# A change to a kernel

A Trainium2 kernel in raw Bass. Each change is traced through the code before it is run; then its result is given, and at the end why.

## The inputs

From the reference program:

~~~python
D_MODEL = 1024
BATCH = 1
SEQ = 512
DEPTH = 2
N_MIXERS = 2
EPS = 1e-6
SSM_EXPAND = 2
SSM_D_INNER = SSM_EXPAND * D_MODEL
SSM_HEAD_DIM = 64
SSM_HEADS = SSM_D_INNER // SSM_HEAD_DIM
SSM_GROUPS = 8
SSM_HEADS_PER_GROUP = SSM_HEADS // SSM_GROUPS
SSM_STATE = 128
SSM_CONV = 4
SSM_CHUNK = 128
SSM_BC_DIM = SSM_GROUPS * SSM_STATE
SSM_CONV_DIM = SSM_D_INNER + 2 * SSM_BC_DIM
SSM_IN_DIM = SSM_D_INNER + SSM_CONV_DIM + SSM_HEADS
ATT_HEAD_DIM = 64
ATT_Q_HEADS = D_MODEL // ATT_HEAD_DIM
ATT_KV_HEADS = 4
ATT_GQA = ATT_Q_HEADS // ATT_KV_HEADS
ATT_WIDTH = ATT_Q_HEADS * ATT_HEAD_DIM
ATT_KV_WIDTH = ATT_KV_HEADS * ATT_HEAD_DIM
ATT_IN_DIM = 2 * ATT_WIDTH + 2 * ATT_KV_WIDTH
WINDOW = 128
ATT_BLOCK = 128
ROPE_THETA = 500000.0
ROPE_DIM = ATT_HEAD_DIM // 4
N_SSM_LAYERS = (DEPTH + 1) // 2
N_ATT_LAYERS = DEPTH // 2
N_META = 16
BLOCK_Q = 128
ROPE_THETA_2 = 10000.0
RMS_EPS = 1e-6
DA_HEADS = 8
DA_HEAD_DIM = 64
DSA_HEADS = 16
DSA_HEAD_DIM = 64
IDX_HEADS = 8
def setup_inputs(seed=0):
    out = dict(first_inputs(seed))
    for name, value in second_inputs(seed + 1).items():
        if name != "x":
            out[name + "_2"] = value
    return out
def setup_inputs(seed=0):
    import zlib
    import numpy as np
    out = dict(_drawn_inputs(seed))
    spreads = {}
    factors = {'att_sinks': 5.256,
     'da_norm_2': 3.997,
     'da_lambda_q1_2': 8.0,
     'da_lambda_k1_2': 3.408,
     'da_lambda_q2_2': 2.951,
     'da_subln_2': 5.237,
     'dsa_norm_2': 6.074,
     'dsa_idx_k_norm_2': 8.0,
     'ffn_norm_2': 4.202,
     'ffn_conv_b_2': 4.296}
    for name, (base, spread) in spreads.items():
        noise = np.random.default_rng([zlib.crc32(name.encode()), seed]).standard_normal(out[name].shape)
        drawn = base * np.exp(spread * noise) if base else spread * noise
        out[name] = __import__('jax').numpy.asarray(drawn.astype(out[name].dtype))
    for name, factor in factors.items():
        out[name] = (out[name] * factor).astype(out[name].dtype)
    return out
~~~

## The kernel

This version passes the check below. Parts that the changes do not touch are left out, as marked.

~~~python
import concourse.bass as bass
from concourse import mybir
from contextlib import ExitStack
import numpy as np
F32 = mybir.dt.float32
F32R = mybir.dt.float32r
BF16 = mybir.dt.bfloat16
I32 = mybir.dt.int32
ACT = mybir.ActivationFunctionType
ALU = mybir.AluOpType
AX = mybir.AxisListType
P = 128
DM = 1024
KT = DM // P
SEQ = 512
# ... lines 16 to 18 left out
NEG = -1e30
# ... lines 20 to 26 left out
FF = 2816
FT = FF // P
FK = FT // 2
TOPK = 128
TILES = [(a, min(P, T2 - a)) for a in range(0, T2, P)]
# ... lines 32 to 34 left out
V_CW = P
V_ROWS = [122, 128, 88, 88, 88, 88]
def constants():
# ... lines 38 to 51 left out
    causal = np.where(tri.T > 0, 0, NEG).astype(np.float32)
    before = np.where(np.arange(P)[None] > np.arange(P)[:, None], 0, NEG).astype(np.float32)
# ... lines 54 to 60 left out
def wait(eng, sem, value):
    if not isinstance(value, int) or value > 0:
        eng.wait_ge(sem, value)
class Steps:
    def __init__(self, sem):
        self.sem, self.per, self.base, self.k = sem, 0, 0, 0
    def begin(self, i):
        self.base, self.k = i * self.per, 0
    def mark(self, ins):
        ins.then_inc(self.sem, 1)
# ... lines 71 to 76 left out
class Stream:
    def __init__(self, iterations, units, kt, source, dmas=1):
        self.iterations, self.units, self.kt, self.source, self.dmas = iterations, units, kt, source, dmas
        self.depth = 3 if units % 3 == 0 else 2
        self.slots, self.pre = [2 * d * kt * P for d in range(self.depth)], 0
        assert iterations == 1 or units % self.depth == 0
    def after(self, i, u, d):
        u += d
        if u >= self.units:
            i, u = i + 1, u - self.units
        return None if isinstance(i, int) and i >= self.iterations else (i, u)
class Core:
    def __init__(self, nc, a, out, ctx):
        self.nc, self.a, self.out, self.ctx = nc, a, out, ctx
        sb = self.sb
# ... lines 92 to 96 left out
        self.wide, self.wide_parts = self.two_names("wide", [P, FT, T2])
# ... lines 98 to 104 left out
        self.identb = sb("identb", [P, P], BF16)
        self.maskb = sb("maskb", [P, 2 * P], BF16)
# ... lines 107 to 110 left out
        self.neglam = sb("neglam", [P, 1])
        self.drow = sb("drow", [P, 4, SSM_HEADS])
        self.dexp = sb("dexp", [P, 16])
        self.nsink = sb("nsink", [P, 16])
        self.wdt = sb("wdt", [P, KT, SSM_HEADS])
# ... lines 116 to 121 stand in the diff
        self.project_done, self.project_free, self.project_half = (self.sem("project_" + x) for x in ("done", "free", "half"))
        self.projected = self.halved = 0
        self.acc, self.sq, self.rstd = sb("norm_acc", [P, T2]), sb("norm_sq", [P, T2]), sb("norm_rstd", [P, T2])
        names = ("high", "low", "squared", "accumulated", "summed", "rstd_steps", "post_steps", "normalised")
# ... lines 126 to 131 left out
    def sb(self, name, shape, dt=F32, ctx=None):
        return (ctx or self.ctx).enter_context(self.nc.sbuf_tensor(name, shape, dt))
    def sem(self, name):
        return self.ctx.enter_context(self.nc.semaphore(name))
# ... lines 136 to 139 left out
    def part(self, st, u, low):
        at = st.slots[u % st.depth] + low * st.kt * P
        return self.parts[:, at:at + st.kt * P]
    def load(self, sp, st, i, u, refill=False):
        if refill:
            sp.wait_ge(self.w_low, st.first + st.units * (i - 1) + u + 1)
            sp.sem_inc(self.granted, 1)
# ... lines 147 to 150 left out
        st.base = list(self.loads)
        st.first = self.split
# ... lines 153 to 155 left out
    def stream(self, sp, st, nxt):
# ... lines 157 to 160 left out
        if nxt is not None:
            for u in range(nxt.units):
                over = [x for x in range(st.units) if x == u or x * st.kt < (u + 1) * nxt.kt and u * nxt.kt < (x + 1) * st.kt]
                if over:
                    sp.wait_ge(self.w_low, st.first + st.units * (st.iterations - 1) + over[-1] + 1)
# ... lines 166 to 172 left out
    def low(self, pool, st, at):
        if at is None:
            return
        i, u = at
        pool.wait_ge(self.w_high, st.first + st.units * i + u + 1)
        self.nc.gpsimd.tensor_tensor(self.part(st, u, 1), self.slot(u, st.kt), self.part(st, u, 0).bitcast(F32), ALU.subtract).then_inc(self.w_low, 1)
    def low_on_vector(self, dve, st, at):
        if at is None:
            return
        i, u = at
        dve.wait_ge(self.w_high, st.first + st.units * i + u + 1)
        self.nc.vector.tensor_tensor(self.part(st, u, 1), self.slot(u, st.kt), self.part(st, u, 0).bitcast(F32), ALU.subtract).then_inc(self.w_low, 1)
    def split_ready(self, pe, st, i, u):
        pe.wait_ge(self.w_low, st.first + st.units * i + u + 1)
# ... lines 187 to 189 left out
    def low_all(self, pool, st):
        with pool.Fori(0, st.iterations) as i:
            for u in range(st.units):
                self.low(pool, st, (i, u))
    def product(self, st, u, out, x, start=True, stop=True, before=None, tiles=None):
        hi, lo = self.part(st, u, 0), self.part(st, u, 1)
# ... lines 196 to 205 left out
class Spread:
    def __init__(self, k, kt, x, high, low):
        self.k, self.kt, self.x, self.high, self.low = k, kt, x, high, low
# ... lines 209 to 214 left out
    def dve(self, dve, f):
        k = self.k
        dve.wait_ge(k.nsem["high"], self.base["high"] + f + 1)
        k.nc.vector.tensor_tensor(self.low(f), self.x(f), self.high(f).bitcast(F32), ALU.subtract).then_inc(k.nsem["low"], 1)
    def ready(self, pe, f):
        pe.wait_ge(self.k.nsem["low"], self.base["low"] + f + 1)
# ... lines 221 to 228 left out
def setup(k, first, tables):
    nc, a, ps = k.nc, k.a, k.ps
    with ExitStack() as ctx:
        def sb(n, s, d=F32):
            return k.sb(n, s, d, ctx)
# ... lines 234 to 268 left out
        with nc.Block() as block:
            @block.sync
            def _(sp):
# ... lines 272 to 281 left out
            def _(pool):
# ... lines 283 to 289 left out
            def _(pe):
# ... lines 291 to 306 left out
            def _(act):
# ... lines 308 to 312 left out
            def _(dve):
                steps = Steps(k.sem("setup_steps"))
                def do(ins):
                    steps.mark(ins)
                    steps.settle(dve)
                do(nc.vector.memset(k.eps[:], EPS))
                nc.vector.memset(k.acc[:], 0.0).then_inc(ns["accumulated"], 1)
                for f in range(KT + 1):
# ... lines 321 to 323 left out
                    if f:
                        dve.wait_ge(ns["accumulated"], f)
                        dve.wait_ge(ns["squared"], f)
                        nc.vector.tensor_tensor(k.acc[:, 0:SEQ], k.acc[:, 0:SEQ], k.sq[:, 0:SEQ], ALU.add).then_inc(ns["accumulated"], 1)
# ... lines 328 to 336 left out
class Tables:
# ... lines 338 to 346 left out
    def act(self, act):
        nc, k = self.k.nc, self.k
        act.wait_ge(self.s_v, 1)
        nc.scalar.activation(k.drow[:, 3, :], k.drow[:, 2, :], ACT.Exp).then_inc(self.s_a, 1)
        nc.scalar.activation(self.lsum, self.lsum, ACT.Exp).then_inc(self.s_a, 1)
# ... lines 352 to 354 left out
    def dve(self, dve):
        nc, k, ang, turns = self.k.nc, self.k, self.ang, self.turns
        steps = self.steps
        def do(ins):
            steps.mark(ins)
            steps.settle(dve)
        dve.wait_ge(self.s_small, 16 * 10)
        do(nc.vector.tensor_tensor(self.lprod, self.lam[:, 0:2, :], self.lam[:, 2:4, :], ALU.mult))
        nc.vector.reduce_sum(self.lsum, self.lprod, AX.X).then_inc(self.s_v, 1)
# ... lines 364 to 380 left out
        nc.vector.tensor_scalar(turns, turns, -1.0, float(np.pi / 2), ALU.mult, ALU.add).then_inc(self.s_v, 1)
# ... lines 382 to 386 left out
class Norm:
# ... lines 388 to 400 left out
    def sum_over_partitions(self, T, bank, x, first=True, last=True):
# ... lines 402 to 405 left out
    def pe(self, pe):
        k, n, at = self.k, self.k.nsem, self.base
        pe.wait_ge(n["accumulated"], at["accumulated"])
# ... lines 409 to 420 left out
    def rms(self, act, j, T, bank, summed):
        nc, k, n, at = self.k.nc, self.k, self.k.nsem, self.base
        act.wait_ge(n["summed"], at["summed"] + summed)
        total = k.ps[:, bank, :] if T == SEQ else k.ps[:, bank:bank + 2, 0:HALF]
        nc.scalar.activation(self.view(k.sq, T), total, ACT.Ln, scale=1.0 / (self.kt * P), bias=k.eps[:]).then_inc(n["rstd_steps"], 1)
        act.wait_ge(n["rstd_steps"], at["rstd_steps"] + 2 * j + 1)
        nc.scalar.activation(k.rstd[:, 0:T], k.sq[:, 0:T], ACT.Exp, scale=-0.5).then_inc(n["rstd_steps"], 1)
    def act(self, act):
        nc, n, at = self.k.nc, self.k.nsem, self.base
# ... lines 430 to 447 left out
    def dve(self, dve):
        nc, k, n, at = self.k.nc, self.k, self.k.nsem, self.base
        dve.wait_ge(n["rstd_steps"], at["rstd_steps"] + 2)
        if self.post:
            y, gain, res, tmp, _ = self.post
# ... lines 453 to 524 left out
        def do(ins):
            steps.mark(ins)
            steps.settle(dve)
# ... lines 528 to 553 left out
def ssm(k, st, nxt, pre, tables):
    nc, ps = k.nc, k.ps
    v = nc.vector
    with ExitStack() as ctx:
        def sb(n, s, d=F32):
            return k.sb("ssm_" + n, s, d, ctx)
        u, cw, cv, zs = k.wide[:, 16:20, 0:3 + SEQ], sb("conv", [P, 4, SEQ]), sb("xbc", [P, 4, SEQ]), k.wide[:, 20:22, 0:SEQ]
# ... lines 561 to 568 left out
        sem = {x: k.sem("ssm_" + x) for x in (
            "lin_done", "lin_free", "conv", "silu", "group", "tr", "cb", "xt", "xd", "cbm", "seg", "m",
            "bt", "ebc", "dec", "cs", "y", "state", "gate")}
# ... lines 572 to 579 left out
        TR, CB, Y, S = ps[:, 2, :], ps[:, 3, :], (ps[:, 5, :], ps[:, 6, :]), ps[:, 7, :]
        def scal(q, c, r=None):
            return gs[:, q * CHUNKS + c, :] if r is None else gs[:, q * CHUNKS + c, r:r + 1]
        with nc.Block() as block:
            @block.sync
            def _(sp):
# ... lines 586 to 611 left out
            def _(pe):
                def piece(i, p):
                    k.split_ready(pe, st, i, p)
                    wait(pe, sem["lin_free"], 6 * i + p - 1)
                    first = isinstance(i, int) and i == p == 0
# ... lines 617 to 619 left out
                    wait(pe, sem["silu"], 4 * s + 4)
# ... lines 621 to 669 left out
            def _(act):
# ... lines 671 to 674 left out
                        wait(act, sem["conv"], 4 * i - 3 + p if not isinstance(i, int) or i else 0)
# ... lines 676 to 694 left out
                            act.wait_ge(sem["conv"], 4 * (i - 1) + q + 1)
                            nc.scalar.activation(cv[:, q, :], cw[:, q, :], ACT.Silu).then_inc(sem["silu"], 1)
# ... lines 697 to 719 left out
            def _(pool):
# ... lines 721 to 747 left out
            def _(dve):
                def do(ins):
                    steps.mark(ins)
                    steps.settle(dve)
                def conv(s, q):
                    tile = (2 * s, 2 * s + 1, 16 + s, 24 + s)[q]
                    dve.wait_ge(sem["lin_free"], 6 * s + q + 1)
                    wait(dve, sem["silu"], 4 * s)
                    acc = cw[:, q, :]
                    def do(ins):
                        conv_steps.mark(ins)
                        conv_steps.settle(dve)
                    do(v.tensor_scalar(acc, u[:, q, 0:SEQ], k.col(V_CW + tile), k.col(V_CB + tile), ALU.mult, ALU.add))
                    for j in range(1, 4):
                        ins = v.scalar_tensor_tensor(acc, u[:, q, j:j + SEQ], k.col(V_CW + 32 * j + tile), acc, ALU.mult, ALU.add)
# ... lines 763 to 765 left out
                            ins.then_inc(sem["conv"], 1)
                def chunk(s, c):
# ... lines 768 to 779 left out
                    for r in range(RPG):
                        ins = v.tensor_scalar(seg[:, r, :], bc[:, c, r, :], scal(1, c, r), 0.0, ALU.subtract, ALU.min)
# ... lines 782 to 844 left out
class Deferred:
# ... lines 846 to 848 left out
        self.k, self.gain, self.st, self.last, self.waiting = k, gain, st, last, waiting
        self.s_free, self.freed, self.low_on_vector = s_free, freed, low_on_vector
# ... lines 851 to 854 left out
    def low(self, dve, f):
        k, s = self.k, self.spread
        dve.wait_ge(k.nsem["high"], s.base["high"] + f + 1)
        k.nc.vector.scalar_tensor_tensor(s.low(f), k.res[:, f, :], k.col(self.gain + f), s.high(f).bitcast(F32),
                                         ALU.mult, ALU.subtract).then_inc(k.nsem["low"], 1)
# ... lines 860 to 862 left out
    def add(self, dve, f):
        k, n, at = self.k, self.k.nsem, self.norm.base
# ... lines 865 to 868 left out
        k, st = self.k, self.st
# ... lines 870 to 877 left out
        k, st = self.k, self.st
# ... lines 879 to 888 left out
def project(k, name, st, nxt, ksplit, x, parts, T, store, stored, pre=None, given=None, gain=None, low_on_vector=True):
# ... lines 890 to 893 left out
    s_done, s_free, s_half = k.project_done, k.project_free, k.project_half
# ... lines 895 to 907 left out
    after = None if gain is None else Deferred(k, gain, nxt, s_free, per * st.iterations + b_done, lambda dve: take(dve, st.iterations - 1, tiles - 1),
                                               nxt.pre, low_on_vector)
    with nc.Block() as block:
        @block.sync
        def _(sp):
            k.stream(sp, st, nxt)
        @block.tensor
        def _(pe):
            def step(i):
                for u in range(st.units):
                    tile, part = divmod(u, ksplit)
                    k.split_ready(pe, st, i, u)
                    for b, (c, w) in enumerate(hs):
# ... lines 921 to 923 left out
                        first = isinstance(i, int) and tile == b == 0
# ... lines 925 to 937 left out
        def _(act):
# ... lines 939 to 977 left out
        def _(dve):
# ... lines 979 to 990 left out
            def step(i):
                for t in range(tiles):
# ... lines 993 to 1010 left out
                    nc.vector.tensor_tensor(k.acc[:, 0:T], k.acc[:, 0:T], k.sq[:, 0:T], ALU.add).then_inc(n["accumulated"], 1)
# ... lines 1012 to 1020 left out
def swa(k, st, nxt, pre):
    nc, ps = k.nc, k.ps
    v = nc.vector
    with ExitStack() as ctx:
        def sb(n, s, d=F32):
            return k.sb("swa_" + n, s, d, ctx)
        raw, rop = sb("raw", [P, 3, SEQ]), sb("roped", [P, 3, SEQ])
        vT, vt, gate = sb("vT", [P, SEQ]), sb("v", [P, 4, 64]), k.wide[:, 8:16, 0:SEQ]
        t1, t2 = sb("t1", [P, SEQ]), sb("t2", [P, SEQ])
        p, pn, pt = sb("p", [P, 4, 2 * P]), sb("pn", [P, 4, 2 * P]), sb("pt", [P, 4, 2, P])
        mx, nm, den, es, rd = (sb(x, [P, 4]) for x in ("mx", "nm", "den", "es", "rd"))
        nsg = sb("nsg", [P, 4])
        sem = {x: k.sem("swa_" + x) for x in (
            "lin_done", "lin_free", "rot", "rope", "vtr", "v", "s", "nm", "exp", "es", "pn", "t", "pt", "pv", "out")}
        steps = Steps(k.sem("swa_steps"))
        S = ps[:, 2:4, :].rearrange("p b (x j) -> p (b x) j", x=2)
# ... lines 1037 to 1041 left out
        with nc.Block() as block:
            @block.sync
            def _(sp):
                k.stream(sp, st, nxt)
            @block.tensor
            def _(pe):
                def piece(i, q):
                    k.split_ready(pe, st, i, q)
                    wait(pe, sem["lin_free"], 6 * i + q - 1)
                    first = isinstance(i, int) and i == q == 0
                    k.product(st, q, ps[:, q % 2, :], k.hx(0, SEQ), before=(lambda f: pre.ready(pe, f)) if first else None).then_inc(sem["lin_done"], 1)
# ... lines 1053 to 1059 left out
                def vtr(s):
                    pe.wait_ge(sem["lin_free"], 6 * s + 2)
                    wait(pe, sem["exp"], 16 * s)
                    for t in range(4):
                        m = nc.tensor.transpose(ps[:, 2, t * P:(t + 1) * P], vT[:, t * P:(t + 1) * P], k.ident)
                    m.then_inc(sem["vtr"], 1)
                def scores(s, n):
# ... lines 1067 to 1069 left out
                    else:
                        pe.wait_ge(sem["exp"], 16 * s + 4 * n)
# ... lines 1072 to 1081 left out
                def trans(s, n):
                    pe.wait_ge(sem["pn"], 4 * s + n + 1)
# ... lines 1084 to 1125 left out
            def _(act):
                def evict(i, q):
# ... lines 1128 to 1133 left out
                    elif q == 1:
                        wait(act, sem["vtr"], i)
# ... lines 1136 to 1138 left out
                def vtok(s):
                    act.wait_ge(sem["vtr"], s + 1)
                    wait(act, sem["pv"], 4 * s)
                    nc.scalar.activation(vt[:], ps[:, 2, :].rearrange("p (t d) -> p t d", t=4)[:, :, 0:64], ACT.Copy).then_inc(sem["v"], 1)
                def exps(s, n):
                    act.wait_ge(sem["nm"], 4 * s + n + 1)
                    wait(act, sem["pn"], 4 * s + n)
                    k0 = 0 if n else P
                    for r in range(4):
                        nc.scalar.activation(p[:, r, k0:2 * P], S[:, r, k0:2 * P], ACT.Exp, bias=nm[:, r:r + 1], scale=0.125,
                                             accum_out=den[:, r:r + 1]).then_inc(sem["exp"], 1)
                    nc.scalar.activation(es[:], es[:], ACT.Exp).then_inc(sem["es"], 1)
# ... lines 1151 to 1179 left out
            def _(dve):
                def do(ins):
                    steps.mark(ins)
                    steps.settle(dve)
                def step(s):
# ... lines 1185 to 1187 left out
                    for q in range(3):
# ... lines 1189 to 1192 left out
                        v.tensor_tensor(rop[:, q, :], t1[:], t2[:], ALU.add).then_inc(sem["rope"], 1)
# ... lines 1194 to 1196 left out
                    for n in range(4):
# ... lines 1198 to 1201 left out
                        v.tensor_tensor(es[:], nm[:], nsg[:], ALU.subtract).then_inc(sem["nm"], 1)
# ... lines 1203 to 1207 left out
                        v.tensor_tensor(pn[:, :, k0:2 * P], p[:, :, k0:2 * P], rd[:].unsqueeze(2).to_broadcast([P, 4, w]),
                                        ALU.mult).then_inc(sem["pn"], 1)
# ... lines 1210 to 1219 left out
                for u in range(st.units):
                    k.low_on_vector(dve, st, st.after(0, u, st.depth))
                for s in range(KV):
                    step(s)
def pairs(k, name, st, nxt, diff, pre=None, mb=None, vall=None, head=None):
# ... lines 1225 to 1236 left out
    with ExitStack() as ctx:
        def sb(n, s, d=F32):
            return k.sb(f"{name}_{n}", s, d, ctx)
        raw = k.wide[:, 8:10, :] if diff else k.wide[:, 20:22, :]
        rop, t1, t2 = k.wide[:, 10:12, :], k.wide[:, 12:14, :], k.wide[:, 14, :]
        vT, vt = k.wide[:, 15, :], sb("v", [P, 5, P])
        maps = 1 if diff else 2
        p, pn = k.wide[:, 16:18, :], k.wide[:, 18:18 + maps, :]
        pt, mx, nm, den, rd = sb("pt", [P, maps, 512]), sb("mx", [P, 2]), sb("nm", [P, 2]), sb("den", [P, 2]), sb("rd", [P, 2])
        ptl = sb("ptl", [META, maps, META])
        osq, lnv, rstd = (k.wide[:, j, :] for j in range(19, 22)) if diff else (None,) * 3
        def head(s):
# ... lines 1249 to 1258 stand in the diff
        with nc.Block() as block:
            @block.sync
            def _(sp):
                sync_first(sp)
                k.stream(sp, st, nxt)
            @block.gpsimd
# ... lines 1265 to 1271 stand in the diff
                def piece(i, q, tiles):
                    u, b = divmod(q, 2)
                    if tiles[0] == 0:
                        k.split_ready(pe, st, i, u)
                        wait(pe, sem["lin_free"], NP * i + q - 1)
                    first = pre and isinstance(i, int) and i == q == 0
                    m = k.product(st, u, ps[:, b, 0:HALF], k.hx(b * HALF, HALF), before=(lambda f: pre.ready(pe, f)) if first else None, tiles=tiles)
                    if tiles[-1] == KT - 1:
                        m.then_inc(sem["lin_done"], 1)
# ... lines 1281 to 1287 stand in the diff
                        m = nc.tensor.matmul(ps[:, 4 - 2 * q + b, 0:HALF], k.rot2, raw[:, q, b * HALF:(b + 1) * HALF], start=True, stop=True)
                    m.then_inc(sem["rot"], 1)
                def vtr(s):
                    wait(pe, sem["o"], 5 * s)
                    wait(pe, sem["pt"], 5 * s)
                    for t, (c, n) in enumerate(TILES):
                        m = nc.tensor.transpose(ps[0:n, 6 + t // 4, (t % 4) * P:(t % 4 + 1) * P], vT[:, c:c + n], k.ident)
                    m.then_inc(sem["vtr"], 1)
                def scores(s, n):
                    c, nq = TILES[n]
# ... lines 1298 to 1318 stand in the diff
                    if n == 0:
                        pe.wait_ge(sem["v"], s + 1)
                        if diff:
# ... lines 1322 to 1333 stand in the diff
                    m.then_inc(sem["t"], 1)
                def pv(s, n):
# ... lines 1336 to 1345 stand in the diff
                            r = pt[0:w, x, b * nq:(b + 1) * nq] if b < 4 else ptl[:, x, :]
                            m = nc.tensor.matmul(O[d, 0:nq], vt[0:w, b, d], r, start=b == 0, stop=b == n)
                    m.then_inc(sem["pv"], 1)
                def squares(s):
                    pe.wait_ge(sem["osq"], s + 1)
                    for b in range(2):
                        m = nc.tensor.matmul(ps[:, 6 + b, 0:HALF], k.ones, osq[:, b * HALF:(b + 1) * HALF], start=True, stop=True)
                    m.then_inc(sem["oss"], 1)
# ... lines 1354 to 1409 left out
            def _(act):
                act_first(act)
                def evict(i, q):
# ... lines 1413 to 1418 left out
                    else:
                        wait(act, sem["vtr"], i)
                        dst = vT[:, b * HALF:(b + 1) * HALF]
                    nc.scalar.activation(dst, ps[:, b, 0:HALF], ACT.Copy).then_inc(sem["lin_free"], 1)
                def vtok(s):
# ... lines 1424 to 1429 left out
                    act.wait_ge(sem["vtr"], s + 1)
                    wait(act, sem["pv"], 5 * s)
                    nc.scalar.activation(vt[:, 0:4, :].rearrange("p t d -> p (t d)"), ps[:, 6, :], ACT.Copy)
# ... lines 1433 to 1442 stand in the diff
                    act.wait_ge(sem["t"], 5 * s + n + 1)
                    wait(act, sem["pv"], 5 * s + n)
                    if n == 4:
# ... lines 1446 to 1448 left out
                def store_o(s, n):
                    c, nq = TILES[n]
                    act.wait_ge(sem["pv"], 5 * s + n + 1)
                    nc.scalar.activation(head(s)[:, c:c + nq], O[:, 0:nq], ACT.Copy).then_inc(sem["o"], 1)
                def pieces(i, slot):
                    for j, tiles in slots[slot]:
                        if tiles[-1] == KT - 1:
                            evict(i, j)
                            if j % 2:
                                k.high(act, st, st.after(i, j // 2, st.depth))
                def take_sum(s):
                    act.wait_ge(sem["oss"], s + 1)
                    nc.scalar.activation(both(lnv), ps[:, 6:8, 0:HALF], ACT.Copy).then_inc(sem["rstd"], 1)
                def rms(s):
                    act.wait_ge(sem["rstd"], 3 * s + 1)
                    nc.scalar.activation(lnv, lnv, ACT.Ln, scale=1.0 / P, bias=k.eps[:]).then_inc(sem["rstd"], 1)
                    act.wait_ge(sem["rstd"], 3 * s + 2)
                    wait(act, sem["out"], s)
                    nc.scalar.activation(rstd, lnv, ACT.Exp, scale=-0.5).then_inc(sem["rstd"], 1)
                def squares(s):
                    act.wait_ge(sem["o"], 5 * s + 5)
                    nc.scalar.activation(osq, head(s), ACT.Square).then_inc(sem["osq"], 1)
# ... lines 1471 to 1518 left out
            def _(dve):
                dve_first(dve)
                def do(ins):
                    steps.mark(ins)
                    steps.settle(dve)
                def head_norm(s):
                    dve.wait_ge(sem["rstd"], 3 * s + 3)
                    v.scalar_tensor_tensor(head(s), head(s), k.sub8[:], rstd,
                                           ALU.mult, ALU.mult).then_inc(sem["out"], 1)
                def step(s, norm=True):
# ... lines 1529 to 1532 left out
                    dve.wait_ge(sem["cos"], 2 * s + 2)
                    for q in range(2):
                        dve.wait_ge(sem["rot"], 2 * s + q + 1)
# ... lines 1536 to 1566 stand in the diff
                    pre.dve(dve)
                for u in range(st.units if diff else 0):
                    k.low_on_vector(dve, st, st.after(0, u, st.depth))
                step(0, norm=False)
# ... lines 1571 to 1577 left out
def index(k, st, vst, nxt, pre, mb, vall, ctx):
# ... lines 1579 to 1581 left out
    def sb(n, s, d=F32):
        return k.sb("idx_" + n, s, d, ctx)
    rop, raw, t1, t2 = k.wide[:, 0:5, :], k.wide[:, 5:10, :], k.wide[:, 10, :], k.wide[:, 11, :]
    wiT, wi = k.wide[:, 16, :], sb("wi", [P, 5, NH])
    kn, lnv, rstd = (k.wide[:, j, :] for j in (12, 13, 14))
    rel, sc, m8 = k.wide[:, 5:5 + NH, :], k.wide[:, 15, :], sb("m8", [P, 8])
    s_done, s_free, s_wip, s_sq, s_ss, s_r, s_kn, s_rot, s_rope, s_s, s_rel, s_acc, s_ones = (k.sem("idx_" + x) for x in (
        "lin_done", "lin_free", "wi_product", "squares", "summed", "rstd", "kn", "rot", "rope", "scores", "relu", "acc", "m"))
# ... lines 1590 to 1603 left out
    def pe_program(pe):
        def rotate(j):
            if j == 4:
                pe.wait_ge(s_kn, 1)
            else:
                pe.wait_ge(s_free, 2 * order.index(j) + 2)
# ... lines 1610 to 1613 left out
        for j in range(st.units):
            k.split_ready(pe, st, 0, j)
            for b in range(2):
                wait(pe, s_free, 2 * j + b - 1)
                k.product(st, j, ps[:, b, 0:HALF], k.hx(b * HALF, HALF), before=(lambda f: pre.spread.ready(pe, f)) if j == b == 0 else None).then_inc(s_done, 1)
# ... lines 1619 to 1633 left out
        pe.wait_ge(s_free, 2 * st.units)
# ... lines 1635 to 1649 left out
        def scores(n):
            c, nq = TILES[n]
            N = c + nq
# ... lines 1653 to 1673 left out
    def act_program(act):
        pre.act(act)
        for j, u in enumerate(order):
            if u in (4, 5):
                act.wait_ge(s_done, 2 * j + 2)
            for b in range(2 if u < 4 else 0):
                act.wait_ge(s_done, 2 * j + b + 1)
                wait(act, s_free, 2 * j)
                nc.scalar.activation(raw[:, u, b * HALF:(b + 1) * HALF], ps[:, b, 0:HALF], ACT.Copy).then_inc(s_free, 1)
# ... lines 1683 to 1686 left out
            if j == 1:
                act.wait_ge(s_free, 4)
# ... lines 1689 to 1693 left out
            if j == 2:
                act.wait_ge(s_ss, 1)
                nc.scalar.activation(both(lnv), ps[:, 4:6, 0:HALF], ACT.Ln, scale=1.0 / P, bias=k.eps[:]).then_inc(s_r, 1)
                act.wait_ge(s_r, 1)
                nc.scalar.activation(rstd, lnv, ACT.Exp, scale=-0.5).then_inc(s_r, 1)
        act.wait_ge(s_rtok, 2)
        def store_values(j):
# ... lines 1701 to 1703 left out
            nc.scalar.activation(vall[0:META, j, 4, :], ps[0:META, 7, 0:P], ACT.Copy, scale=rtok[0:META, 4:5]).then_inc(s_vout, 1)
        def relus(n):
            c, nq = TILES[n]
            N = c + nq
            for x in range(NH):
# ... lines 1709 to 1712 left out
                nc.scalar.activation(rel[0:nq, x, 0:N], flat[:, 0:N], ACT.Relu, scale=0.125).then_inc(s_rel, 1)
# ... lines 1714 to 1728 left out
    def dve_program(dve):
        def do(ins):
            steps.mark(ins)
            steps.settle(dve)
        pre.dve(dve)
        pre.rstd_ready(dve)
        def evict(dst, j):
            for b in range(2):
                dve.wait_ge(s_free, 2 * j)
                dve.wait_ge(s_done, 2 * j + b + 1)
                v.tensor_tensor(dst[:, b * HALF:(b + 1) * HALF], ps[:, b, 0:HALF], k.rstd[:, b * HALF:(b + 1) * HALF], ALU.mult).then_inc(s_free, 1)
# ... lines 1740 to 1742 left out
        for j, u in enumerate([0, 1, 2, 3, 4]):
            if u == 4:
                dve.wait_ge(s_r, 2)
                v.scalar_tensor_tensor(raw[:, 4, :], raw[:, 4, :], k.col(V_IDX), rstd, ALU.mult, ALU.mult).then_inc(s_kn, 1)
                dve.wait_ge(s_kn, 1)
            else:
                dve.wait_ge(s_free, 2 * order.index(u) + 2)
# ... lines 1750 to 1752 left out
            v.tensor_tensor(rop[:, u, :], t1, t2, ALU.add).then_inc(s_rope, 1)
# ... lines 1754 to 1758 left out
        do(v.tensor_copy(mb[:, 0, 0:P], k.maskb[:, P:2 * P]))
        for n in range(1, 5):
            c, nq = TILES[n]
            N = c + nq
            for x in range(NH):
# ... lines 1764 to 1766 left out
                if x == 0:
                    v.tensor_scalar(sc[0:nq, 0:N], rel[0:nq, x, 0:N], w, None, ALU.mult).then_inc(s_acc, 1)
                else:
                    v.scalar_tensor_tensor(sc[0:nq, 0:N], rel[0:nq, x, 0:N], w, sc[0:nq, 0:N], ALU.mult, ALU.add).then_inc(s_acc, 1)
                dve.wait_ge(s_acc, q + 1)
            do(v.memset(sc[0:nq, 0:META], 1e30))
            do(v.scalar_tensor_tensor(sc[0:nq, c:N], k.maskf[0:nq, P:P + nq], 1e8, sc[0:nq, c:N], ALU.mult, ALU.add))
            for _ in range(TOPK // 8):
                do(v.max(m8[0:nq, :], sc[0:nq, 0:N]))
                do(v.match_replace(sc[0:nq, 0:N], m8[0:nq, :], sc[0:nq, 0:N], -3e38))
            do(v.tensor_scalar(mb[0:nq, n, 0:N], sc[0:nq, 0:N], -2e38, NEG, ALU.is_gt, ALU.mult))
        steps.end()
    return sync_program, pool_program, pe_program, act_program, dve_program
def ffn_up(k, name, l, st, nxt, pre, ctx):
    nc, ps = k.nc, k.ps
    v = nc.vector
    w0, w2 = (2 + 2 * l) * P, (3 + 2 * l) * P
    KEPT = FT - 4
    with k.nc.sbuf_tensor(name + "_hidden_plain", [P, FT, T2], F32) as plain:
        pass
# ... lines 1787 to 1825 stand in the diff
        def _(sp):
            k.stream(sp, st, nxt)
        @block.tensor
        def _(pe):
            def step(i):
# ... lines 1831 to 1837 stand in the diff
                        if head:
                            pre.norm.pe(pe)
            step(0)
            with pe.Fori(1, st.iterations) as i:
                step(i)
        @block.scalar
        def _(act):
            def step(i, start=False, split=True):
                final = isinstance(i, int) and i == last
                for x in range(4):
# ... lines 1848 to 1854 stand in the diff
                            k.high(act, nxt, (0, y))
                    tap(act, i, x)
                    if x % 2:
                        silu(act, i, x // 2)
# ... lines 1859 to 1867 left out
            for i in range(KEPT // 2, st.iterations):
                step(i, split=False)
        @block.vector
        def _(dve):
            def step(i, start=False, split=True):
                final = isinstance(i, int) and i == last
                for x in range(4):
                    if final and x == 3:
                        conv(dve, i, 2)
                        return
                    evict(dve, i, x)
                    if x:
                        conv(dve, i, x - 1)
                    elif not start:
                        conv(dve, i - 1, 3)
                    k.low_on_vector(dve, st, st.after(i, x, st.depth))
                    if final and x == 2:
                        for y in range(nxt.pre):
                            k.low_on_vector(dve, nxt, (0, y))
# ... lines 1887 to 1889 left out
                            spread.dve(dve, 2 * i - 2)
                    if x == 2:
                        out(dve, i, 0)
# ... lines 1893 to 1899 stand in the diff
            with dve.Fori(1, KEPT // 2) as i:
                step(i)
# ... lines 1902 to 1913 stand in the diff
        spread.dve(dve, KEPT), spread.dve(dve, KEPT + 1)
        conv(dve, last, 3)
        out(dve, last, 1)
        for y in range(nxt.pre, nxt.depth):
            k.low_on_vector(dve, nxt, (0, y))
        spread.dve(dve, KEPT + 2), spread.dve(dve, KEPT + 3)
    return Pending(spread, rest_act, rest_dve)
def finish(k, pre):
    nc, ps = k.nc, k.ps
    with ExitStack() as ctx:
        o = k.sb("out_tok", [P, 4, DM], F32, ctx)
        s_t, s_c, s_out = k.sem("fin_transposed"), k.sem("fin_copied"), k.sem("out_stored")
        with nc.Block() as block:
            @block.tensor
            def _(pe):
# ... lines 1929 to 1938 left out
            def _(act):
# ... lines 1940 to 1944 left out
            def _(dve):
                pre.dve(dve)
            @block.sync
            def _(sp):
                for t in range(4):
                    sp.wait_ge(s_c, t + 1)
                    sp.dma_start(k.out[0, t * P:(t + 1) * P, :], o[:, t, :]).then_inc(s_out, 16)
                sp.wait_ge(s_out, 64)
def build(nc, a, out, probe=None, dump=None):
    with ExitStack() as ctx:
# ... lines 1955 to 1981 left out
        S = {
# ... lines 1983 to 2007 left out
        def done(x):
# ... lines 2009 to 2011 left out
            with nc.Block() as block:
                @block.sync
                def _(sp):
# ... lines 2015 to 2069 left out
        with ExitStack() as own:
            mb = k.sb("mb", [P, 5, T2], BF16, own)
# ... lines 2072 to 2097 left out
~~~

## The check

Each version is built for the chip and then run in the instruction-level simulator with its race detector on. The run must end, and the outputs must be finite and agree with the reference within bounds. A version can fail by a data race, a semaphore race, a deadlock, NaN or inf, wrong values, a read of memory that it has not written, or a refusal by the build. The simulator fills memory that was never written with NaN and refuses most reads of bytes that still belong to an earlier tile.

## Change 1, to the kernel above

~~~diff
--- before.py
+++ after.py
@@ -116,6 +116,8 @@
         self.ps = ctx.enter_context(nc.psum_tensor("ps", [P, 8, 512], F32))
         self.loaded = [self.sem(f"weights_loaded{s}") for s in range(self.SLOTS)]
         self.granted = self.sem("refills_granted")
+        self.passed = self.sem("waits_passed")
+        self.up_sem = {x: self.sem("up_" + x) for x in ("done", "free", "tap", "conv", "silu", "out", "zero", "conv_middle")}
         self.w_high, self.w_low = self.sem("weights_high"), self.sem("weights_low")
         self.split = 0
         self.loads = [0] * self.SLOTS
@@ -1249,10 +1251,16 @@
             return k.wide[:, bass.ds(s, 1), :].rearrange("p a t -> p (a t)")
         sem = {x: k.sem(f"{name}_{x}") for x in (
             "lin_done", "lin_free", "cos", "rot", "rope", "v", "s", "nm", "exp", "pn", "t", "pt", "pv", "o") + (
-            ("vtr", "osq", "oss", "rstd", "out", "turn") if diff else ())}
+            ("vtr", "osq", "oss", "rstd", "out", "sheet") if diff else ())}
+        sem["masked"] = k.sem(f"{name}_masked")
         steps = Steps(k.sem(name + "_steps"))
         S = ps[:, 2:6, :].rearrange("p (c x) j -> p c (x j)", c=2)
         TP = ps[:, 6:8, :]
+        MAPS = (1, 0) if diff else (0, 1)
+        sheet = sb("causal", [P, SEQ + P], BF16) if diff else None
+        def mask(n):
+            c, nq = TILES[n]
+            return sheet[0:nq, SEQ - c:SEQ + nq] if diff else mb[0:nq, n, 0:c + nq]
         O = ps[:, 7, :] if diff else ps[:, 3, P:3 * P]
         def blocks(n):
             return [(b, *TILES[b]) for b in range(n + 1)]
@@ -1265,7 +1273,8 @@
             def _(pool):
                 pool_first(pool)
                 if not diff:
-                    k.low_all(pool, st)
+                    for at in ((0, 0), (0, 1), (1, 0)):
+                        k.low(pool, st, at)
             @block.tensor
             def _(pe):
                 pe_first(pe)
@@ -1281,7 +1290,7 @@
                 def rot(s, q):
                     if q == 0:
                         pe.wait_ge(sem["lin_free"], NP * s + NP)
-                        wait(pe, sem["exp"], 10 * s)
+                        wait(pe, sem["masked"], 10 * s)
                     elif not diff:
                         wait(pe, sem["o"], 5 * s)
                     for b in range(2):
@@ -1298,21 +1307,18 @@
                     N = c + nq
                     if n == 0:
                         pe.wait_ge(sem["rope"], 2 * s + 2)
-                    elif n < 4 or diff:
-                        pe.wait_ge(sem["exp"], 10 * s + 2 * n)
+                    else:
+                        pe.wait_ge(sem["masked"], 10 * s + 2 * n)
+                        if n == 4 and not diff:
+                            pe.wait_ge(sem["o"], 5 * s + 3)
                         if n == 4:
-                            pe.sem_inc(sem["turn"], 1)
+                            pe.sem_inc(k.passed, 1)
                     for lo, hi in ((0, min(N, 512)), (512, N)):
                         if lo >= hi:
                             continue
-                        masked = not diff or hi > c
-                        at = max(lo, c) if diff else lo
-                        for x in range(2):
+                        for x in MAPS:
                             h = slice(64 * x, 64 * x + 64)
-                            m = nc.tensor.matmul(S[0:nq, x, lo:hi], rop[h, 0, c:N], rop[h, 1, lo:hi], start=True, stop=not masked)
-                        for x in range(2 if masked else 0):
-                            mask = k.maskb[0:nq, P:P + nq] if diff else mb[0:nq, n, lo:hi]
-                            m = nc.tensor.matmul(S[0:nq, x, at:hi], k.identb[0:nq, 0:nq], mask, start=False, stop=True)
+                            m = nc.tensor.matmul(S[0:nq, x, lo:hi], rop[h, 0, c:N], rop[h, 1, lo:hi], start=True, stop=True)
                     m.then_inc(sem["s"], 1)
                 def trans(s, n):
                     _, nq = TILES[n]
@@ -1322,12 +1328,9 @@
                             wait(pe, sem["rstd"], 3 * s - 2)
                     if n < 4:
                         wait(pe, sem["pt"], 5 * s + n)
-                    if n < 4 or diff:
-                        pe.wait_ge(sem["pn"], 5 * s + n + 1)
-                    if n == 4 and diff:
-                        pe.sem_inc(sem["turn"], 1)
-                    if n == 3 and not diff:
-                        pe.wait_ge(sem["o"], 5 * s + 3)
+                    pe.wait_ge(sem["pn"], 5 * s + n + 1)
+                    if n == 4:
+                        pe.sem_inc(k.passed, 1)
                     for x in range(maps):
                         for b, a, w in blocks(n):
                             m = nc.tensor.transpose(TP[0:w, x, b * nq:(b + 1) * nq], pn[0:nq, x, a:a + w], k.ident[0:nq, 0:nq])
@@ -1336,10 +1339,8 @@
                     _, nq = TILES[n]
                     pe.wait_ge(sem["pt"], 5 * s + n + 1)
                     wait(pe, sem["o"], 5 * s + n)
-                    if n == 2 and not diff:
-                        pe.wait_ge(sem["exp"], 10 * s + 8)
                     if n == 3 and not diff:
-                        pe.wait_ge(sem["pn"], 5 * s + 5)
+                        pe.wait_ge(sem["masked"], 10 * s + 10)
                     for b, a, w in blocks(n):
                         for x in range(maps):
                             d = slice(0, P) if diff else slice(64 * x, 64 * x + 64)
@@ -1433,10 +1434,9 @@
                     nc.scalar.activation(vt[0:META, 4, :], ps[0:META, 7, 0:P], ACT.Copy).then_inc(sem["v"], 1)
                 def exps(s, n):
                     c, nq = TILES[n]
-                    act.wait_ge(sem["nm"], 5 * s + n + 1)
-                    wait(act, sem["pn"], 5 * s + n)
-                    for x in range(2):
-                        nc.scalar.activation(p[0:nq, x, 0:c + nq], S[0:nq, x, 0:c + nq], ACT.Exp, bias=nm[0:nq, x:x + 1], scale=0.125,
+                    for j, x in enumerate(MAPS):
+                        act.wait_ge(sem["nm"], 10 * s + 2 * n + j + 1)
+                        nc.scalar.activation(p[0:nq, x, 0:c + nq], p[0:nq, x, 0:c + nq], ACT.Exp, bias=nm[0:nq, x:x + 1], scale=0.125,
                                              accum_out=den[0:nq, x:x + 1]).then_inc(sem["exp"], 1)
                 def store_pt(s, n):
                     _, nq = TILES[n]
@@ -1536,31 +1536,42 @@
                         do(v.tensor_tensor(both(t2), ps[:, 4 - 2 * q:6 - 2 * q, 0:HALF], both(sin), ALU.mult))
                         v.tensor_tensor(rop[:, q, :], t1[:, q, :], t2, ALU.add).then_inc(sem["rope"], 1)
                         dve.wait_ge(sem["rope"], 2 * s + q + 1)
+                    if not diff:
+                        k.low_on_vector(dve, st, st.after(s, 1, st.depth))
                     for n, (c, nq) in enumerate(TILES):
                         N = c + nq
                         dve.wait_ge(sem["s"], 5 * s + n + 1)
-                        if diff:
-                            do(v.reduce_max(mx[0:nq, :], S[0:nq, :, 0:N], AX.X))
-                        else:
-                            for x in range(2):
-                                do(v.reduce_max(mx[0:nq, x:x + 1], S[0:nq, x, 0:N], AX.X))
-                        v.tensor_scalar(nm[0:nq, :], mx[0:nq, :], -0.125, None, ALU.mult).then_inc(sem["nm"], 1)
-                        dve.wait_ge(sem["exp"], 10 * s + 2 * n + 2)
-                        do(v.reciprocal(rd[0:nq, :], den[0:nq, :]))
-                        wait(dve, sem["t"], 5 * s + n)
-                        if diff:
-                            do(v.tensor_scalar(rd[0:nq, 1:2], rd[0:nq, 1:2], k.neglam[0:nq, :], None, ALU.mult))
-                            do(v.tensor_scalar(pn[0:nq, 0, 0:N], p[0:nq, 1, 0:N], rd[0:nq, 1:2], None, ALU.mult))
-                            v.scalar_tensor_tensor(pn[0:nq, 0, 0:N], p[0:nq, 0, 0:N], rd[0:nq, 0:1], pn[0:nq, 0, 0:N],
-                                                   ALU.mult, ALU.add).then_inc(sem["pn"], 1)
-                        else:
-                            do(v.tensor_scalar(pn[0:nq, 0, 0:N], p[0:nq, 0, 0:N], rd[0:nq, 0:1], None, ALU.mult))
-                            v.tensor_scalar(pn[0:nq, 1, 0:N], p[0:nq, 1, 0:N], rd[0:nq, 1:2], None, ALU.mult).then_inc(sem["pn"], 1)
+                        wait(dve, sem["pn"], 5 * s + n)
+                        dve.sem_inc(k.passed, 1)
+                        for j, x in enumerate(MAPS):
+                            v.tensor_tensor_reduce(p[0:nq, x, 0:N], S[0:nq, x, 0:N], mask(n), 1.0, -3e38, ALU.add, ALU.max,
+                                                   accum_out=mx[0:nq, x:x + 1]).then_inc(sem["masked"], 1)
+                            dve.wait_ge(sem["masked"], 10 * s + 2 * n + j + 1)
+                            v.tensor_scalar(nm[0:nq, x:x + 1], mx[0:nq, x:x + 1], -0.125, None, ALU.mult).then_inc(sem["nm"], 1)
+                        if not diff and n == 2:
+                            k.low_on_vector(dve, st, st.after(s + 1, 0, st.depth))
+                        for j, x in enumerate(MAPS):
+                            dve.wait_ge(sem["exp"], 10 * s + 2 * n + j + 1)
+                            do(v.reciprocal(rd[0:nq, x:x + 1], den[0:nq, x:x + 1]))
+                            if j == 0:
+                                wait(dve, sem["t"], 5 * s + n)
+                            if not diff:
+                                ins = v.tensor_scalar(pn[0:nq, x, 0:N], p[0:nq, x, 0:N], rd[0:nq, x:x + 1], None, ALU.mult)
+                            elif x:
+                                do(v.tensor_scalar(rd[0:nq, 1:2], rd[0:nq, 1:2], k.neglam[0:nq, :], None, ALU.mult))
+                                do(v.tensor_scalar(pn[0:nq, 0, 0:N], p[0:nq, 1, 0:N], rd[0:nq, 1:2], None, ALU.mult))
+                            else:
+                                ins = v.scalar_tensor_tensor(pn[0:nq, 0, 0:N], p[0:nq, 0, 0:N], rd[0:nq, 0:1], pn[0:nq, 0, 0:N], ALU.mult, ALU.add)
+                        ins.then_inc(sem["pn"], 1)
                         if diff and norm and n == 0:
                             head_norm(s - 2)
                         if diff and n in (1, 3, 4):
                             k.low_on_vector(dve, st, st.after(s + 1, n // 2, st.depth))
                     steps.end()
+                if diff:
+                    v.memset(sheet[:, 0:SEQ], 0.0).then_inc(sem["sheet"], 1)
+                    v.tensor_copy(sheet[:, SEQ:SEQ + P], k.maskb[:, P:2 * P]).then_inc(sem["sheet"], 1)
+                    dve.wait_ge(sem["sheet"], 2)
                 for u in range(st.depth if diff else 0):
                     k.low_on_vector(dve, st, (0, u))
                 if pre:
@@ -1787,39 +1798,38 @@
     hidden = k.sb(name + "_hidden", [P, FT, T2], F32R, ctx)
     cc = plain[:, KEPT:FT, :]
     u = k.sb(name + "_u", [P, 4, 2 + T2], F32, ctx)
-    s_done, s_free, s_tap, s_conv, s_silu, s_out = (k.sem(f"{name}_{x}") for x in ("done", "free", "tap", "conv", "silu", "out"))
-    first = k.sem(name + "_zero")
-    s_mid = k.sem(name + "_conv_middle")
-    last = st.iterations - 1
+    s_done, s_free, s_tap, s_conv, s_silu, s_out = (k.up_sem[x] for x in ("done", "free", "tap", "conv", "silu", "out"))
+    first, s_mid = k.up_sem["zero"], k.up_sem["conv_middle"]
+    last, past = st.iterations - 1, l * st.iterations
     def tile(x, t):
         return x[:, bass.ds(t, 1), :].rearrange("p a t -> p (a t)")
     spread = Spread(k, FT, lambda f: tile(k.wide, f), lambda f: tile(hidden, f), lambda f: tile(k.wide_parts, f))
     def tap(act, i, x):
         t = 2 * i + x // 2 + FT * (x % 2)
-        act.wait_ge(s_free, 8 * i + 2 * x + 2)
+        act.wait_ge(s_free, 8 * (i + past) + 2 * x + 2)
         nc.scalar.activation(cc[:, x, :], u[:, x, 0:T2], ACT.Identity, scale=k.col(w0 + t), bias=k.col(w2 + 2 * FT + t)).then_inc(s_tap, 1)
     def silu(act, i, y):
-        act.wait_ge(s_conv, 4 * i + 2 * y + 1)
+        act.wait_ge(s_conv, 4 * (i + past) + 2 * y + 1)
         nc.scalar.activation(cc[:, 2 * y, :], cc[:, 2 * y, :], ACT.Silu).then_inc(s_silu, 1)
     def high(act, i, y):
-        act.wait_ge(s_out, 2 * i + y + 1)
+        act.wait_ge(s_out, 2 * (i + past) + y + 1)
         spread.act(act, 2 * i + y)
     def evict(dve, i, x):
         for b in range(2):
-            dve.wait_ge(s_done, 8 * i + 2 * x + b + 1)
+            dve.wait_ge(s_done, 8 * (i + past) + 2 * x + b + 1)
             v.tensor_tensor(u[:, x, 2 + b * HALF:2 + (b + 1) * HALF], ps[:, 2 + (2 * x + b) % 4, 0:HALF], k.rstd[:, b * HALF:(b + 1) * HALF],
                             ALU.mult).then_inc(s_free, 1)
     def conv(dve, i, x):
         t = 2 * i + x // 2 + FT * (x % 2)
-        dve.wait_ge(s_free, 8 * i + 2 * x + 2)
-        dve.wait_ge(s_tap, 4 * i + x + 1)
+        dve.wait_ge(s_free, 8 * (i + past) + 2 * x + 2)
+        dve.wait_ge(s_tap, 4 * (i + past) + x + 1)
         acc = cc[:, x, :]
         v.scalar_tensor_tensor(acc, u[:, x, 1:1 + T2], k.col(w0 + 2 * FT + t), acc, ALU.mult, ALU.add).then_inc(s_mid, 1)
-        dve.wait_ge(s_mid, 4 * i + x + 1)
+        dve.wait_ge(s_mid, 4 * (i + past) + x + 1)
         v.scalar_tensor_tensor(acc, u[:, x, 2:2 + T2], k.col(w2 + t), acc, ALU.mult, ALU.add).then_inc(s_conv, 1)
     def out(dve, i, y):
-        dve.wait_ge(s_conv, 4 * i + 2 * y + 2)
-        dve.wait_ge(s_silu, 2 * i + y + 1)
+        dve.wait_ge(s_conv, 4 * (i + past) + 2 * y + 2)
+        dve.wait_ge(s_silu, 2 * (i + past) + y + 1)
         v.tensor_tensor(tile(k.wide, 2 * i + y), cc[:, 2 * y, :], cc[:, 2 * y + 1, :], ALU.mult).then_inc(s_out, 1)
     with nc.Block() as block:
         @block.sync
@@ -1831,7 +1841,7 @@
                 for x in range(4):
                     k.split_ready(pe, st, i, x)
                     for b in range(2):
-                        wait(pe, s_free, 8 * i + 2 * x + b - 3)
+                        wait(pe, s_free, 8 * (i + past) + 2 * x + b - 3)
                         head = isinstance(i, int) and x == b == 0
                         k.product(st, x, ps[:, 2 + (2 * x + b) % 4, 0:HALF], k.hx(b * HALF, HALF),
                                   before=(lambda f: pre.spread.ready(pe, f)) if head else None).then_inc(s_done, 1)
@@ -1848,7 +1858,7 @@
                     if final and x == 3:
                         silu(act, i, 1)
                         return
-                    act.wait_ge(s_done, 8 * i + 2 * x + 2)
+                    act.wait_ge(s_done, 8 * (i + past) + 2 * x + 2)
                     k.high(act, st, st.after(i, x, st.depth))
                     if final and x == 2:
                         for y in range(nxt.pre):
@@ -1893,7 +1903,7 @@
                         if not start and (split or i - 1 <= KEPT // 2 - 1):
                             spread.dve(dve, 2 * i - 1)
             v.memset(u[:, :, 0:2], 0.0).then_inc(first, 1)
-            dve.wait_ge(first, 1)
+            dve.wait_ge(first, l + 1)
             pre.dve(dve)
             pre.rstd_ready(dve)
             step(0, start=True)
@@ -1902,12 +1912,12 @@
             for i in range(KEPT // 2, st.iterations):
                 step(i, split=False)
     def rest_act(act):
-        act.wait_ge(s_out, FT - 1)
+        act.wait_ge(s_out, FT * l + FT - 1)
         spread.act(act, KEPT), spread.act(act, KEPT + 1)
         tap(act, last, 3)
         for y in range(nxt.pre, nxt.depth):
             k.high(act, nxt, (0, y))
-        act.wait_ge(s_out, FT)
+        act.wait_ge(s_out, FT * l + FT)
         spread.act(act, KEPT + 2), spread.act(act, KEPT + 3)
     def rest_dve(dve):
         evict(dve, last, 3)
~~~

### Trace

1. Hunks in order.
- Core gains `passed` and eight shared `up_sem` semaphores.
- In `pairs`, `turn` goes, and `sheet` (diff only) and `masked` come. New names are `MAPS`, the bf16 tile `causal` [128,640] and `mask(n)`.
- For the non-diff call, the gpsimd block does three lows instead of `low_all`.
- PE: `rot` and `scores` wait on `masked` instead of `exp`. The mask matmuls go. Waits in `trans` and `pv` move.
- ACT: `exps` reads `p` in place instead of S, and waits on `nm` at 10 per step.
- DVE: `tensor_tensor_reduce` adds the mask and takes the maximum. Non-diff gains two `low_on_vector` calls per step, and diff builds the sheet.
- `ffn_up` uses the shared semaphores offset by `past`.

2. Shared `up_sem`. Does every count per layer equal the offset? FT = 2816/128 = 22. `2 * i + y` must cover 22 tiles, so there are 11 iterations and `past` = 11 at l=1.
- done and free: 8 × 11 = 88 = 8·past. The last `evict(dve, last, 3)` is in `rest_dve`, but still counts.
- tap, conv and middle: 44 = 4·past. silu and out: 22 = 2·past, which matches `FT * l + FT`.
- zero: one per layer, `l + 1`.

At l=1, i=0, x=0, b=0, PE waits for 88−3 = 85, already reached by layer 0's evictions. At x=2, b=0 it waits for 89, the first eviction of layer 1. The counts agree, given that l runs 0, 1 (the calls are left out).

3. Masks. The old diff path added `k.maskb[0:nq, P:P + nq]` to columns c to c+nq only. The sheet holds zeros in 0:512 and that block in 512:640. `sheet[0:nq, SEQ-c:SEQ+nq]` at n=0 is 512:640. At n=2 (c=256) it is 256:640, 384 wide. At n=4 (c=512, nq=16) it is 0:528. The widths equal N. Both writes are on DVE and `dve.wait_ge(sem["sheet"], 2)` covers them before the steps. For non-diff, `mb` is written by DVE in `index` with settled `do`, and DVE now reads it. One input is PSUM and the other SBUF, which is legal for VectorE.

4. Softmax chain on x. `p = S + mask`, mx is the maximum, nm = −0.125·mx, and exp(0.125·p + nm) sums into den. This is the earlier arithmetic. `masked` reaches 10s+2n+j+1 before mx is read, and `nm` the same count before ACT reads p. With MAPS=(1,0), j=0 handles x=1: rd1 times neglam, then pn = p1·rd1, settled. Then j=1 adds p0·rd0 and carries the `pn` increment. `ins` is defined in both modes. In non-diff, pn[0] carries no increment, but a settled reciprocal and the pn[1] multiply follow on DVE, whose queue the Trainium skill gives as strict FIFO.

5. Can p be overwritten early? The reduce for n follows `wait(dve, sem["pn"], 5 * s + n)`, and the previous exp was already awaited by DVE. Dropping `wait(act, sem["pn"], ...)` is covered, since nm for tile n comes after that DVE wait.

6. PSUM. Non-diff S puts x=0 in banks 2 and 3 and x=1 in 4 and 5; O sits in bank 3. For n<4, N ≤ 512, so bank 3 is untouched by scores. Scores for n=4 waits `o` ≥ 5s+3, so ACT has finished with O of tile 2. `pv(s, 3)` waits `masked` ≥ 10s+10, so DVE has finished reading bank 3. `rot` with q=0 writes banks 4 and 5 after `masked` ≥ 10s; q=1 writes 2 and 3. Does the `o` wait deadlock? It needs pv(2) before scores(4) on PE. The PE order is left out; the old scores(4) carried no wait of its own, while pv(2) waited `exp` 8 and trans(3) waited `o` 3, so pv(2) evidently preceded it. No collision is seen.

7. `passed` is incremented by PE and DVE and no printed line waits on it. It can satisfy nothing wrongly.

8. Lows of the non-diff stream. Two rows of `raw` are projected with two halves each, so units = 2, depth = 2. Pool does (0,0), (0,1), (1,0). DVE in step s does `st.after(s, 1, 2)` = (s+1,1), and after n=2 `st.after(s + 1, 0, 2)` = (s+2,0). Step 0 gives (1,1) and (2,0); step 3 gives (4,1) and (5,0). No unit is missed. At the end, an integer s yields None; the loop's tail is left out.

9. All of these increment one semaphore, `w_low`, and it is waited on by count. With F = `st.first`, Pool's (1,0) raises it to F+3 and DVE's (1,1) to F+4. `split_ready(pe, st, 1, 0)` waits for F+3. Is Pool's (1,0) ordered before DVE's (1,1)?
- DVE (1,1) waits `w_high` ≥ F+4, which ACT raises after evicting j=3 of step 0, and follows rope(0), which needs rot from PE.
- Pool (1,0) waits only `w_high` ≥ F+3, after j=1.
- PE's units (0,0) and (0,1) need only F+1 and F+2, which come from Pool's first two lows.

So ACT reaching F+4 does not prove that Pool has finished (1,0); it only made it ready. The Pool block has nothing afterwards that DVE waits on.

10. Other possible chains. The sync refill of (1,1) waits F+2, so it does not include (1,0); the refill of (2,0) waits F+3 itself and is exposed the same way. The chain could close only if PE passed `split_ready(1,0)` before rot(0,1). PE's program order is left out, but the pieces of step 1 are spread over the slots of step 0's attention. On the printed lines, if DVE's (1,1) lands while Pool's (1,0) is running, `w_low` shows F+3 and PE reads a low half of (1,0) still being written. The old `low_all` kept every such increment of the stream in Pool's own program.

11. Later trips. Once DVE does (1,1), all following lows are on DVE in queue order, so the exposure is only at this hand-over.

12. Weighing. Arithmetic, PSUM order and the `ffn_up` counts hold. The one fault found is the wait for F+3 on `w_low`, which either Pool's increment for (1,0) or DVE's for (1,1) can meet. The race detector would be expected to report that as a semaphore race. The doubt is the hidden PE order, which might close the chain.

Verdict before the run: it fails with a semaphore race (chance of passing: 42 in 100).

### Result

The version passed the check. It also gave the right result on a Trainium2 chip.

## Why change 1 passed

A near version failed with a data race:

~~~text
RaceCondition: Single-core race (core 0)
READ(wide) without proper synchronization with prior op WRITE(wide) which is DVE instruction #948, but this READ is only synchronized with DVE instructions through #947.
Prior Instruction I-6936 : DVE TensorTensor wait:S[da_rot]>=1 out=[dt.float32@wide_set+7392:[[11616, 128], [1, 528]]] in=[dt.float32@ps_set+2048:[[4096, 128], [512, 2], [1, 264]], dt.float32@cst_set+1424:[[1953, 128], [1, 528]]] op=AluOpType.mult  update:S[da_steps]++1
[cut]
~~~

From that version to this one:

~~~diff
--- before.py
+++ after.py
@@ -1252,5 +1252,5 @@
         sem = {x: k.sem(f"{name}_{x}") for x in (
             "lin_done", "lin_free", "cos", "rot", "rope", "v", "s", "nm", "exp", "pn", "t", "pt", "pv", "o") + (
-            ("vtr", "osq", "oss", "rstd", "out") if diff else ())}
+            ("vtr", "osq", "oss", "rstd", "out", "sheet") if diff else ())}
         sem["masked"] = k.sem(f"{name}_masked")
         steps = Steps(k.sem(name + "_steps"))
@@ -1570,6 +1570,7 @@
                     steps.end()
                 if diff:
-                    do(v.memset(sheet[:, 0:SEQ], 0.0))
-                    do(v.tensor_copy(sheet[:, SEQ:SEQ + P], k.maskb[:, P:2 * P]))
+                    v.memset(sheet[:, 0:SEQ], 0.0).then_inc(sem["sheet"], 1)
+                    v.tensor_copy(sheet[:, SEQ:SEQ + P], k.maskb[:, P:2 * P]).then_inc(sem["sheet"], 1)
+                    dve.wait_ge(sem["sheet"], 2)
                 for u in range(st.depth if diff else 0):
                     k.low_on_vector(dve, st, (0, u))
~~~

The pass turns most clearly on how `sheet` is built before the first `step`. The two writes carry their own semaphore: `.then_inc(sem["sheet"], 1)` twice, then `dve.wait_ge(sem["sheet"], 2)`. They therefore leave `da_steps` untouched.

The near version wrapped the same writes in `do`, whose `steps.mark` raises `da_steps` by two before any step. The rule comes from the code: `begin` sets `self.base, self.k = i * self.per, 0`, so a step's waits count from its own start and ignore earlier marks. With two stray increments, waits in step 0 can be met by older increments, up to two short. `do` calls `settle` in a printed line, but the body of `settle` and the call of `begin` are in lines not printed, so that detail is likely.

The message fits. The multiply into `wide`, `do(v.tensor_tensor(both(t2), ...))`, raises `da_steps`, and the next reader is synchronized only through #947, one short of that write, #948. It does not print the reader; likely it is the add `t1[:, q, :], t2`, which needs t2. The Trainium skill says consecutive VectorE instructions do not make a read-after-write safe without a semaphore, so a wait that is met too early matters on the chip too.

The trace in hindsight. Steps 9 and 10 led to the wrong forecast, though their counts hold on the printed lines. They built a semaphore race from Pool's low (1,0) and DVE's low (1,1), and assumed that no order joins them because no printed wait names one. Step 10 itself said that a PE order could close the chain, so the finding was a possibility, yet step 12 made it the forecast. The pass shows that the detector raised nothing there; which line orders the pair is not shown by this run.

Step 3 reached the decisive place and closed it with `dve.wait_ge(sem["sheet"], 2)`, which is right. It did not ask why a separate semaphore was used when `do` stood nearby; `begin`, printed in full, shows that marks made before a step shift its counts.

Step 4 rested pn[0]'s completion on queue order as well as on the settled reciprocal that it names. FIFO issue alone does not give visibility; here PE waits for the `pn` increment on the later pn[1] multiply, and that increment covers pn[0] too. Step 6's word "evidently" was an inference. The counts in step 2 recheck: 85 and 89.

To carry over. When setup instructions are added before a loop whose waits restart from `base` and `k`, check whether they raise that loop's step semaphore; here a semaphore of their own kept the sheet's writes off it.
